# A change to a kernel

A Trainium2 kernel in raw Bass. Each change is traced through the code before it is run; then its result is given, and at the end why.

## The inputs

From the reference program:

~~~python
D_MODEL = 1024
BATCH = 1
SEQ = 256
DEPTH = 2
HEAD_DIM = 64
BLOCK = 128
A_HEADS = 8
A_KV_HEADS = 2
WINDOW = 128
B_HEADS = 8
FOX_BIAS_INIT = 3.0
C_HEADS = 8
IDX_HEADS = 4
IDX_DIM = 64
DSA_TOPK_MAX = 256
D_HEADS = 8
MLA_Q_RANK = 256
MLA_KV_RANK = 128
MLA_NOPE = 64
MLA_ROPE = 32
MLA_V = 64
ROPE_THETA = 10000.0
N_EXPERTS = 16
N_GROUPS = 4
EXPERTS_PER_GROUP = N_EXPERTS // N_GROUPS
TOPK_GROUPS = 1
TOPK_EXPERTS = 2
D_FF_EXPERT = 512
LN_EPS = 1e-5
RMS_EPS = 1e-6
ALPHA = (2 * DEPTH) ** 0.25
BETA = (8 * DEPTH) ** -0.25
N_EVEN = (DEPTH + 1) // 2
N_ODD = DEPTH // 2
MIX_WIDTH = A_HEADS * HEAD_DIM + B_HEADS * HEAD_DIM
EVEN_SIZES = (A_HEADS * HEAD_DIM, A_KV_HEADS * HEAD_DIM, A_KV_HEADS * HEAD_DIM,
              B_HEADS * HEAD_DIM, B_HEADS * HEAD_DIM, B_HEADS * HEAD_DIM, B_HEADS)
EVEN_VALUE_SLOTS = (2, 5)
ODD_VALUE_SLOTS = (2,)
N_SUB = 3
HALF_STEP = 0.5
D_FF = 2816
CONV_WIDTH = 4
EPS = 1e-6
LRU_WIDTH = D_MODEL
LRU_HEADS = 8
LRU_C = 8.0
def setup_inputs(seed=0):
    out = dict(first_inputs(seed))
    for name, value in second_inputs(seed + 1).items():
        if name != "x":
            out[name + "_2"] = value
    return out
def setup_inputs(seed=0):
    import zlib
    import numpy as np
    out = dict(_drawn_inputs(seed))
    spreads = {}
    factors = {'even_b_f': 40.008,
     'even_sinks': 2.713,
     'odd_q_norm': 8.0,
     'odd_kv_norm': 8.0,
     'lru_ba_2': 8.0,
     'lru_bx_2': 8.0,
     'ssd_conv_b_2': 3.327,
     'ssd_d_2': 3.231,
     'mlstm_conv_b_2': 2.97,
     'mlstm_norm_g_2': 2.886,
     'mlstm_skip_2': 4.309}
    for name, (base, spread) in spreads.items():
        noise = np.random.default_rng([zlib.crc32(name.encode()), seed]).standard_normal(out[name].shape)
        drawn = base * np.exp(spread * noise) if base else spread * noise
        out[name] = jnp.asarray(drawn.astype(out[name].dtype))
    for name, factor in factors.items():
        out[name] = (out[name] * factor).astype(out[name].dtype)
    return out
~~~

## The kernel

This version passes the check below. Parts that the changes do not touch are left out, as marked.

~~~python
from contextlib import ExitStack
import numpy as np
import concourse.bass as bass
from concourse import mybir
ALU = mybir.AluOpType
ACT = mybir.ActivationFunctionType
F32 = mybir.dt.float32
F32R = mybir.dt.float32r
AX = mybir.AxisListType
P = 128
T = 256
TT = T // P
D = 1024
KD = D // P
HD = 64
MW = P + T
NEG = -1.0e30
SLOTS = 2
SLOT = 6 * D
FG = 256
CH = FG // P
# ... lines 22 to 26 left out
FFN_G = DFF // FG
ALPHA = 4.0 ** 0.25
LN_EPS, EPS = 1e-5, 1e-6
# ... lines 30 to 35 left out
C_ID, C_NEGW, C_NEGC, C_CAUS, C_TRIT, C_BD, C_COS, C_SIN, C_TIE, NCONST = np.cumsum(
# ... lines 37 to 39 left out
        self.name, self.kind, self.n, self.u, self.cb, self.ub, self.v2, self.me = name, kind, n, u, cb, ub, v2, me
# ... lines 41 to 43 left out
        self.pieces, self.used, self.n_proj, self.before, self.direct = [], [], 0, None, None
class Head:
    def __init__(self, kind, h, dk, scale, at, q, k, v):
        self.kind, self.h, self.dk, self.scale, self.at, self.q, self.k, self.v = kind, h, dk, scale, at, q, k, v
# ... lines 48 to 73 left out
    at, out = 0, {}
# ... lines 75 to 86 left out
        src = w.rearrange("(k p) n -> p k n", p=P)
# ... lines 88 to 94 left out
        r.n_proj = len(r.pieces)
    def output(r, w):
        src = w.rearrange("(k p) n -> p k n", p=P)
# ... lines 98 to 103 left out
        r.wb, r.pb, r.sb = used, pieces, splits
# ... lines 105 to 145 left out
        if r.kind in ("even", "moe", "odd"):
# ... lines 147 to 149 left out
    for r, after in zip(work, work[1:]):
        after.before = r
    for r, after in zip(plan, plan[1:]):
        r.scaled_by_pool = r.kind in ("even", "moe", "odd") and after.kind in ("even", "moe", "odd")
    return items, plan, v2
def program(nc, a, out):
    items, plan, v2_end = make_plan(a)
    with ExitStack() as ctx:
        sems = {}
        def S(name):
            if name not in sems:
                sems[name] = ctx.enter_context(nc.semaphore(name))
            return sems[name]
        def sb(name, shape, dt=F32):
# ... lines 164 to 166 left out
        XN = sb("XN", [P, TT, D])
        XT = sb("XT", [P, KD, T])
        ROWB = sb("ROWB", [P, 2, D])
        CON = sb("CON", [P, NCONST])
        COL = sb("COL", [P, ROW_TILES * P])
        MOD = sb("MOD", [P, 2, 72])
        MODA = sb("MODA", [P, 6, KD])
        MODG = sb("MODG", [P, 6, KD])
        ONES = sb("ONES", [P, T])
# ... lines 176 to 180 left out
        BF = sb("BF", [16, 8])
        WQKV = sb("WQKV", [P, 3, 16, 4])
        WGT = sb("WGT", [P, 6, 2, 8, 4])
        ST = sb("ST", [P, 192])
        NAR = 16128
        WGH, WGL = (sb(n, [P, 2, 2 * KD * P], F32R) for n in ("WGH", "WGL"))
# ... lines 187 to 192 left out
        PS = ctx.enter_context(nc.psum_tensor("PS", [P, 8, 512], F32))
        PSY = PS[:, 0:4, :].rearrange("p (t h) n -> p t (h n)", t=TT)
        ID = CON[:, C_ID:C_ID + P]
        def carve(at, *shape):
            n = int(np.prod(shape))
            assert at + n <= NAR, (at, n)
            v = AR[:, at:at + n]
            if len(shape) > 1:
                names = "abcd"[:len(shape)]
                v = v.rearrange(f"p ({' '.join(names)}) -> p {' '.join(names)}",
                                **{k: s for k, s in zip(names, shape)})
            return v
        def col(name, i=0, n=1):
            c = ROWS[name][0] + i
            return COL[:, c:c + n]
# ... lines 208 to 210 left out
            def c(self, ins):
                self.n += 1
                ins.then_inc(S(self.name), 1)
                self.e.wait_ge(S(self.name), self.n)
# ... lines 215 to 229 left out
        DQ = carve(A1, TT, 8, 96)
        DKV = carve(A1 + 1536, TT, 8, 128)
        DK = carve(A1 + 3584, TT, 8, 96)
        SELM = carve(A1 + 5120, MW)
        SCR = carve(A1 + 5120 + MW, MW)
        TMPS = carve(A1 + 5120 + 2 * MW, MW)
# ... lines 236 to 251 left out
        XL = carve(2048, 8, T)
        ZH = carve(4096, 8, T)
        XBC = carve(6144, 12, T)
        RAW = carve(9216, 2, T + 3)
        HWA = carve(9216 + 520, 8, P)
        HWX = carve(9216 + 520 + 1024, 8, P)
        H1 = carve(11784, 8, T)
        H2 = carve(11784 + 2048, 8, T)
        RG = XN[:, :, :].rearrange("p t (k d) -> p (t k) d", d=T)
        IG = XT
        AC = ROWB[:, 1, 0:T]
        DTR = ROWB[:, 1, T:2 * T]
        SPH = carve(11784 + 2048, 6, T)
# ... lines 265 to 279 stand in the diff
        block = ctx.enter_context(nc.Block())
        def units_of(name):
            out_ = []
            if name == "even":
# ... lines 284 to 288 left out
                for h in range(8):
                    out_.append(Head(kind="fox", h=h, dk=HD, scale=HD ** -0.5, at=512 + HD * h,
                                                q=TM[:, :, 768 + HD * h:768 + HD * h + HD],
                                                k=TM[:, :, 1280 + HD * h:1280 + HD * h + HD],
# ... lines 293 to 304 stand in the diff
        AFTER = {r.name: after for r, after in zip(work, work[1:])}
        HYB_TILES = [k for lo, hi in HYB_SPANS for k in range(lo // P, -(-hi // P))]
        TILE_OF = {r.name: [(p, j) for p in range(r.n_proj) for j in range(-(-r.pieces[p][3] // P))]
                   for r in plan if r.name in ("hyb", "mlstm")}
# ... lines 309 to 314 stand in the diff
            for j in range(per):
# ... lines 316 to 469 left out
                        pool.wait_ge(S("tile_out"), EV_BASE["hyb"] + HYB_TILES.index(2 * q + 1) + 1)
# ... lines 471 to 483 left out
        def _(pe):
# ... lines 485 to 507 left out
            def out_rows(r, half=0):
                for q in range(4):
                    out_piece(r, r.n_proj + 4 * half + q, 2 * q, r.sb + KD // 2 * (1 + half))
            def out_piece(r, p, k0, split):
                pe.wait_ge(S("piece_lo"), r.pb + p + 1)
                pe.wait_ge(S("x_low"), split + k0 // 2 + 1)
                _, hi, lo = piece(r, p)
                for k in range(2):
                    for t in range(TT):
                        for q, (x_, w_) in enumerate(((XTH, hi), (XTH, lo), (XTL, hi))):
                            for h in range(2):
                                ins = mm(PSY[:, t, 512 * h:512 * h + 512], x_[:, k0 + k, t * P:(t + 1) * P],
                                         w_[:, k, 512 * h:512 * h + 512], start=p == r.n_proj and k == 0 and q == 0,
                                         stop=p == len(r.pieces) - 1 and k == 1 and q == 2, skip_group_check=True)
                ins.then_inc(S("w_used"), 1)
# ... lines 523 to 546 left out
                    pe.wait_ge(S("tile_out"), EV_BASE[r.name] + f - banks + 1)
# ... lines 548 to 585 left out
                def values(i):
                    u, w, b = r.ub + i, units[i], i % 2
                    pe.wait_ge(S("pt"), u + 1)
                    if u >= 2:
                        pe.wait_ge(S("o"), u - 1)
                    mm(PS[:, 6 + b, 0:HD], PT[:, b, 0:P], w.v[:, 0, :], start=True, stop=True)
                    mm(PS[:, 6 + b, HD:2 * HD], PT[:, b, P:2 * P], w.v[:, 0, :], start=True, stop=False)
                    mm(PS[:, 6 + b, HD:2 * HD], PT[:, b, 2 * P:3 * P], w.v[:, 1, :], start=False, stop=True)\
                        .then_inc(S("o_ps"), 1)
# ... lines 595 to 746 left out
            def hyb(r):
                trn(r.u, XN)
                for f in range(37):
# ... lines 750 to 752 left out
                    if f == LRU_AT:
# ... lines 754 to 766 stand in the diff
                for m, src in enumerate((AC, DTR)):
                    for t in range(TT):
# ... lines 769 to 775 stand in the diff
                            ins = nc.tensor.transpose(PS[:, 4 + 2 * t + j, c * P:(c + 1) * P],
# ... lines 777 to 796 left out
                def head(h):
                    pe.wait_ge(S("mt"), h + 1)
                    if h % 2 == 0 and h >= 4:
                        pe.wait_ge(S("ys"), h // 2 - 1)
                    o = 64 * (h % 2)
                    b = 6 + (h // 2) % 2
                    mm(PS[o:o + 64, b, 0:T], RG_XD[:, 0, 64 * h:64 * h + 64], EH[:, h % 2, 0:T],
# ... lines 804 to 822 stand in the diff
                for f in range(32):
                    project_tile(r, f, 6)
# ... lines 825 to 833 stand in the diff
                            b = 2 + q % 4
# ... lines 835 to 852 stand in the diff
# ... lines 853 to 858 left out
                    if h >= 2:
                        pe.wait_ge(S("ym_read"), h - 1)
                    for t in range(TT):
                        for j in range(4):
                            ins = mm(PS[:, 2 + t, j * P:(j + 1) * P], XM[:, 4 * h + j, 3 + t * P:3 + (t + 1) * P],
                                     BD[:, 2, j, :], start=True, stop=True)
# ... lines 865 to 870 stand in the diff
                    mm(PS[:, 4, P:T], one, MR[0:4, 1, P:T], start=True, stop=True)
                    mm(PS[:, 4, T:MW], tri, ID, start=True, stop=False)
                    mm(PS[:, 4, T:MW], one, MR[0:4, 1, P:T], start=False, stop=True).then_inc(S("mspread"), 1)
# ... lines 874 to 879 left out
                def values(h):
                    pe.wait_ge(S("pm"), h + 1)
                    pe.wait_ge(S("v2"), 2 * (h + 1))
                    for t in range(TT):
                        for s in range(t + 1):
                            c0 = s * T if t == s else P
                            ins = mm(PS[:, 4, MW + t:MW + t + 1], PM[:, c0:c0 + P], ONES[:, 0:1],
                                     start=s == 0, stop=s == t)
                    for t in range(TT):
                        for s in range(t + 1):
                            c0 = s * T if t == s else P
                            ins = mm(PS[:, 6 + t, :], PM[:, c0:c0 + P], VM[:, s, :], start=s == 0, stop=s == t)
                    ins.then_inc(S("num_ps"), 1)
# ... lines 893 to 911 stand in the diff
                pe.wait_ge(S("qkv1"), q + 1)
                k = w * 16 + 4 * h + j
                at = 64 * (k // 8) + 4 * (k % 8)
                mm(PS[0:36, 0, 0:T], WGT[:, :, :, :, :].rearrange("p g m k e -> p (g m k e)")[:, at:at + 36], NQ[:, q % 8, :],
                   start=q == 0, stop=q == 47).then_inc(S("gadd"), 1)
            if plan[0].kind != "even":
                columns()
# ... lines 919 to 922 left out
        VAR, SD, RSTD, SSQ = ST[:, 28:30], ST[:, 30:32], ST[:, 32:34], ST[:, 34:36]
# ... lines 924 to 933 left out
        SPL = ST[:, 96:104]
        NSPL = ST[:, 104:112]
        SPA = [ST[:, 112 + 8 * i:120 + 8 * i] for i in range(5)]
        ENM = ST[:, 152:160].rearrange("p (t h) -> p t h", t=TT)
# ... lines 938 to 943 stand in the diff
# ... lines 944 to 946 left out
            def root(out_, in_):
                count["sqrt"] += 1
                act.wait_ge(S("var"), count["sqrt"])
                f(out_, in_, ACT.Sqrt).then_inc(S("sd"), 1)
            def softplus_exp(e, a_):
                count["sp"] += 1
                act.wait_ge(S("sp_a"), count["sp"])
                f(e, a_, ACT.Exp, scale=-1.0).then_inc(S("sp_e"), 1)
            def trn_out(r, u, mod=False, norm=False):
                for k in range(KD):
                    act.wait_ge(S("xt_ps"), 4 * u + k // 2 + 1)
                    src = PS[:, 4 + k // 2, (k % 2) * T:(k % 2 + 1) * T]
# ... lines 959 to 968 left out
            def squares(r):
                for t in range(TT):
                    act.wait_ge(S("xres"), TT * r.v2 + t + 1)
                    f(XN[:, t, :], X[:, t, :], ACT.Square, accum_out=SSQ[:, t:t + 1]).then_inc(S("ssq"), 1)
                root(SD, VAR)
                act.wait_ge(S("rstd"), r.v2 + 1)
                f(XN[:, 1, :], X[:, 1, :], ACT.Copy, scale=RSTD[:, 1:2]).then_inc(S("xn1"), 1)
            def high(r, p):
                if p >= len(r.pieces):
                    return
                n = r.pieces[p][0]
                act.wait_ge(S(f"w_land{n % SLOTS}"), 48 * (n // SLOTS + 1))
                if p >= 2:
                    act.wait_ge(S("w_used"), r.used[p - 2])
                elif r.cb:
                    act.wait_ge(S("gate_up"), r.cb)
                raw, hi, _ = piece(r, p)
                f(hi, raw, ACT.Copy).then_inc(S("piece_hi"), 1)
# ... lines 987 to 1131 left out
                f(raw, PS[:, f_ % banks, 0:T], ACT.Copy).then_inc(S("tile_out"), 1)
            def tile_out(r, f_, dst, banks):
                act.wait_ge(S("w_used"), r.wb + f_ + 1)
                f(dst, PS[:, f_ % banks, 0:T], ACT.Copy).then_inc(S("tile_out"), 1)
            def hyb(r):
# ... lines 1137 to 1141 left out
                for f_, k in enumerate(HYB_TILES):
# ... lines 1143 to 1155 left out
                    elif k == 36:
                        act.wait_ge(S("w_used"), r.wb + f_ + 1)
                        act.wait_ge(S("small_load"), 16 * N_SMALL)
                        f(SPH[0:16, 4, :], PS[0:16, f_ % 6, 0:T], ACT.Identity, bias=BF[0:16, 1:2]).then_inc(S("tile_out"), 1)
# ... lines 1160 to 1164 left out
                    if f_ == 8:
                        softplus_exp(SPA[1], SPA[0])
# ... lines 1167 to 1182 stand in the diff
                        .then_inc(S("gelu_tanh"), 1)
                for h in range(16):
                    act.wait_ge(S("spread"), h + 1)
                    if h >= 2:
                        act.wait_ge(S("head_ps"), h - 1)
# ... lines 1188 to 1213 stand in the diff
                gate_row_out(r)
                for f_ in range(32):
                    if f_ < 16:
                        tap(r, f_, XM[:, f_, 3:], 6, XC[:, f_, :], "mlstm_conv_w_2", "mlstm_conv_b_2", 16, f_)
                    else:
# ... lines 1219 to 1239 stand in the diff
                    else:
                        act.wait_ge(S("kq_ps"), h)
                        act.wait_ge(S("num_ps"), h)
# ... lines 1243 to 1258 stand in the diff
                prepare(AFTER[r.name])
            def final():
                for t in range(TT):
                    act.wait_ge(S("xres"), TT * v2_end + t + 1)
                    f(XN[:, t, :], X[:, t, :], ACT.Square, accum_out=SSQ[:, t:t + 1]).then_inc(S("ssq"), 1)
# ... lines 1264 to 1270 left out
        def _(dve):
# ... lines 1272 to 1275 left out
            def mark():
                marks[0] += 1
                return V.memset(MARKS[0:1, marks[0]:marks[0] + 1], 0.0)
            def ts(out_, in_, s1, s2=None, o1=ALU.mult, o2=None):
                return V.tensor_scalar(out_, in_, s1, s2, o1, o2) if o2 is not None else \
                    V.tensor_scalar(out_, in_, s1, s2, o1)
            def tt(out_, x_, y_, op=ALU.mult):
                return V.tensor_tensor(out_, x_, y_, op)
            def stt(out_, x_, s, y_, o1, o2):
                return V.scalar_tensor_tensor(out=out_, in0=x_, scalar=s, in1=y_, op0=o1, op1=o2)
            def root(rstd, sd):
                count["var"] += 1
                mark().then_inc(S("var"), 1)
                dve.wait_ge(S("sd"), count["var"])
                c(V.reciprocal(rstd, sd))
# ... lines 1291 to 1306 left out
            def low(r, p):
                if p >= len(r.pieces):
                    return
                dve.wait_ge(S("piece_hi"), r.pb + p + 1)
                raw, hi, lo = piece(r, p)
                tt(lo, raw, hi.bitcast(F32), ALU.subtract).then_inc(S("piece_lo"), 1)
# ... lines 1313 to 1317 left out
            def split_tiles(n, k0, src):
                V.tensor_copy(XTH[:, k0:k0 + 2, :], src).then_inc(S("x_high"), 1)
                dve.wait_ge(S("x_high"), n + 1)
                tt(XTL[:, k0:k0 + 2, :], src, XTH[:, k0:k0 + 2, :].bitcast(F32), ALU.subtract).then_inc(S("x_low"), 1)
# ... lines 1322 to 1347 left out
            def squares(r=None):
                if r:
                    first_low(r, 0)
                count["ssq"] += 2
                dve.wait_ge(S("ssq"), count["ssq"])
                c(ts(VAR, SSQ, 1.0 / D, EPS, ALU.mult, ALU.add))
                root(RSTD, SD)
# ... lines 1355 to 1359 left out
            def diagonals(r):
                i = r.layer * 3 + r.sub
                c(tt(DG, bc(ID.unsqueeze(1), (P, KD, P)), bc(MODG[:, i, :].unsqueeze(2), (P, KD, P))))
                mark().then_inc(S("diag"), 1)
            def residual_gate(r):
                dve.wait_ge(S("row"), r.v2 + 1)
                dve.wait_ge(S("w_used"), r.we)
                for t in range(TT):
# ... lines 1368 to 1374 stand in the diff
                        u, w, b = r.ub + i - 2, units[i - 2], i % 2
# ... lines 1376 to 1380 left out
                        tt(XN[:, :, w.at:w.at + HD], PS[:, 6 + b, 0:2 * HD].rearrange("p (t d) -> p t d", t=TT),
                           bc(RC[:, b, :].unsqueeze(2), (P, TT, HD))).then_inc(S("o"), 1)
                    if i < n:
# ... lines 1384 to 1408 left out
                                c(ins)
# ... lines 1410 to 1415 stand in the diff
                        if u >= 2:
# ... lines 1417 to 1457 left out
            def odd(r):
# ... lines 1459 to 1472 left out
                mark().then_inc(S("cqn"), 1)
                c(ts(WI, TMO[:, :, 960:964], 1.0 / 16))
                for h in range(4):
                    dve.wait_ge(S("dots"), h + 1)
                    for t, (c0, c1) in enumerate(BLK):
                        dst = SCR if h == 0 else TMPS
                        c(ts(dst[:, c0:c1], PS[:, 4 + h, c0:c1], 0.0, WI[:, t, h:h + 1], ALU.max, ALU.mult))
# ... lines 1480 to 1494 stand in the diff
                    rope(DQ[:, t, :, 64:80], DQ[:, t, :, 80:96], DQ[:, t, :, 64:80], DQ[:, t, :, 80:96],
# ... lines 1496 to 1500 left out
                dve.wait_ge(S("dkv"), 1)
# ... lines 1502 to 1508 stand in the diff
                for p in range(r.n_proj, len(r.pieces)):
# ... lines 1510 to 1640 left out
            def hyb(r):
# ... lines 1642 to 1646 left out
                for f_, k in enumerate(HYB_TILES):
# ... lines 1648 to 1651 left out
                        dve.wait_ge(S("tile_out"), EV_BASE["hyb"] + f_ + 1)
                        conv4(XL[:, k - 8, :], RAW[:, k % 2, :], "lru_conv_w_2", "lru_conv_b_2", 8, k - 8, "conv")
                    if 24 <= k < 36:
                        dve.wait_ge(S("tile_out"), EV_BASE["hyb"] + f_ + 1)
                        conv4(XBC[:, k - 24, :], RAW[:, k % 2, :], "ssd_conv_w_2", "ssd_conv_b_2", 12, k - 24, "conv")
                    if f_ == 8:
# ... lines 1658 to 1661 left out
                        mark().then_inc(S("spl"), 1)
                    if f_ == DT_AT + 1:
                        dve.wait_ge(S("row_ps"), r.v2 + 1)
                        dve.wait_ge(S("a_exp"), 1)
                        c(ts(BF[0:16, 5:6], BF[0:16, 5:6], -1.0))
                        dve.wait_ge(S("tile_out"), EV_BASE["hyb"] + DT_AT + 1)
                        softplus(DTR[0:16, :], SPH[0:16, 4, :], *[SPH[0:16, k_, :] for k_ in range(4)])
# ... lines 1669 to 1679 stand in the diff
                        c(tt(IG[:, :, :], IG[:, :, :], XL))
                    if f_ == LRU_AT + 15:
                        dve.wait_ge(S("sd"), count["var"])
# ... lines 1683 to 1696 stand in the diff
                dve.wait_ge(S("acd"), 1)
# ... lines 1698 to 1708 left out
                def ys(k):
# ... lines 1710 to 1739 stand in the diff
                c(V.memset(XM[:, :, 0:3], 0.0))
                split_x(r)
                diagonals(r)
                for k in range(16):
                    if k % 2 == 0:
                        low(r, k // 2 + 2)
                    dve.wait_ge(S("tile_out"), EV_BASE["mlstm"] + k + 1)
                    conv4(XC[:, k, :], XM[:, k, :], "mlstm_conv_w_2", "mlstm_conv_b_2", 16, k, "mconv")
                dve.wait_ge(S("mconv"), 16)
# ... lines 1749 to 1792 stand in the diff
                        diag(5 + h)
                    dve.wait_ge(S("num_ps"), h + 1)
                    dve.wait_ge(S("enm"), 1)
                    den = PS[:, 4, MW:MW + 2]
                    c(ts(DEN, den, -1.0))
                    tt(DEN, DEN, den, ALU.max).then_inc(S("den_read"), 1)
                    dve.wait_ge(S("den_read"), h + 1)
# ... lines 1800 to 1809 left out
                    mark().then_inc(S("hn"), 1)
# ... lines 1811 to 1813 left out
                    dve.wait_ge(S("zm"), 1)
# ... lines 1815 to 1821 stand in the diff
# ... lines 1822 to 1824 left out
                for q in range(4):
                    low(r, r.n_proj + q + 2)
                    dve.wait_ge(S("w_used"), r.used[r.n_proj + q])
# ... lines 1828 to 1863 left out
~~~

## The check

Each version is built for the chip and then run in the instruction-level simulator with its race detector on. The run must end, and the outputs must be finite and agree with the reference within bounds. A version can fail by a data race, a semaphore race, a deadlock, NaN or inf, wrong values, a read of memory that it has not written, or a refusal by the build. The simulator fills memory that was never written with NaN and refuses most reads of bytes that still belong to an earlier tile. The race detector takes semaphore waits and drains, with what follows from them, as order. Queue order serves between TensorE's matmuls and transposes, except in the row-tile case below; on another engine it does not order a compute instruction's write after an earlier compute instruction's read, whatever the distance. It also counts as data races, when nothing orders them, two engines on one PSUM bank and 32-partition quadrant, reads included; two matmuls from different row tiles of one tiling mode into one bank and quadrant; and two Pool instructions in which different Q7 cores both read or both write the same 16 partitions, the cores being counted from each operand's start partition. A wait on an engine's compute instruction covers its earlier compute instructions. Most reads of SBUF or PSUM bytes last written under another tensor's name are refused, padding included.

## Change 1, to the kernel above

~~~diff
--- before.py
+++ after.py
@@ -265,15 +265,16 @@
         EH = carve(11784, 2, MW)
         CBM = carve(11784 + 2 * MW, 2, MW)
         ACD = carve(11784 + 4096, 64)
-        H2_RS = carve(11784, 2, T)
+        H2_RS = carve(11784 + 2048, 2, T)
         XM = carve(0, 16, T + 3)
         ZM = carve(4144, 16, T)
         XC = carve(8240, 16, T)
         BD = carve(12336, 3, 4, P)
+        BDS = [BD, XN[:, :, :].rearrange("p t d -> p (t d)")[:, 0:12 * P].rearrange("p (w j n) -> p w j n", w=3, j=4)]
         EM = carve(13872, MW)
         PM = carve(13872 + MW, MW)
         MR = carve(13872 + 2 * MW, 4, T)
-        SPX = XN[:, :, :].rearrange("p t (k d) -> p (t k) d", d=T)
+        SPX = [XN[0:4, 1, i * T:(i + 1) * T] for i in range(4)] + [EM[0:4, 0:T], PM[0:4, 0:T]]
         NQ = XT
         VM = XN[:, 0, :].rearrange("p (t d) -> p t d", t=TT)
         HN = XN[:, 1, :].rearrange("p (t d) -> p t d", t=TT)
@@ -293,12 +294,12 @@
                                                 v=TM[:, :, 1792 + HD * h:1792 + HD * h + HD]))
             else:
                 for h in range(8):
+                    out_.append(Head(kind="mla", h=h, dk=96, scale=96 ** -0.5, at=512 + HD * h,
+                                                q=DQ[:, :, h, :], k=DK[:, :, h, :], v=DKV[:, :, h, HD:2 * HD]))
+                for h in range(8):
                     out_.append(Head(kind="dsa", h=h, dk=HD, scale=HD ** -0.5, at=HD * h,
                                                 q=TMO[:, :, HD * h:HD * h + HD], k=TMO[:, :, 512:576],
                                                 v=TMO[:, :, 576:640]))
-                for h in range(8):
-                    out_.append(Head(kind="mla", h=h, dk=96, scale=96 ** -0.5, at=512 + HD * h,
-                                                q=DQ[:, :, h, :], k=DK[:, :, h, :], v=DKV[:, :, h, HD:2 * HD]))
             return out_
         BLK = [(0, P), (P, MW)]
         work = [r for r in plan if r.kind != "mod"]
@@ -309,6 +310,7 @@
         DT_AT = HYB_TILES.index(36)
         EV_BASE = {"hyb": 0, "mlstm": 37 if any(r.name == "hyb" for r in plan) else 0}
         LRU_AT = 12
+        NORMED_BANK = (2, 2, 2, 4)
         RG_XD = XN
         def run_turns(eng, total, per, body):
             n = (total - 2) // per
@@ -754,13 +756,14 @@
                         pe.wait_ge(S("lru_load"), 32)
                         pe.wait_ge(S("conv"), 8)
                         pe.wait_ge(S("row"), r.v2 + 1)
-                        for i in range(8):
-                            b = 6 + i % 2
-                            if i >= 2:
-                                pe.wait_ge(S("lru_gates"), 2 * (i - 1))
-                            mm(PS[:, b, 0:T], HWA[:, i, :], XL[:, i, :], start=True, stop=True)
-                            mm(PS[:, b, T:2 * T], HWX[:, i, :], XL[:, i, :], start=True, stop=True)\
-                                .then_inc(S("lru_ps"), 1)
+                    if LRU_AT <= f < LRU_AT + 8:
+                        i = f - LRU_AT
+                        b = 6 + i % 2
+                        if i >= 2:
+                            pe.wait_ge(S("lru_gates"), 2 * (i - 1))
+                        mm(PS[:, b, 0:T], HWA[:, i, :], XL[:, i, :], start=True, stop=True)
+                        mm(PS[:, b, T:2 * T], HWX[:, i, :], XL[:, i, :], start=True, stop=True)\
+                            .then_inc(S("lru_ps"), 1)
                 pe.wait_ge(S("lru_gates"), 16)
                 pe.wait_ge(S("tile_out"), EV_BASE["hyb"] + 37)
                 pe.wait_ge(S("ssd_rows"), 1)
@@ -769,7 +772,7 @@
                         ins = nc.tensor.transpose(PS[:, 1, 32 * m + 16 * t:32 * m + 16 * t + 16],
                                                   src[0:16, t * P:(t + 1) * P], ID[0:16, 0:16])
                 ins.then_inc(S("acd_ps"), 1)
-                pe.wait_ge(S("xbc"), 1)
+                pe.wait_ge(S("xbc"), 3)
                 for t in range(TT):
                     for j in range(2):
                         for c in range(4):
@@ -804,19 +807,27 @@
                        start=True, stop=False)
                     mm(PS[o:o + 64, b, P:T], RG_XD[:, 1, 64 * h:64 * h + 64], EH[:, h % 2, T:MW],
                        start=False, stop=True).then_inc(S("head_ps"), 1)
+                def squares(g):
+                    pe.wait_ge(S("sq"), g + 1)
+                    for j in range(4):
+                        ins = mm(PS[:, 4, 0:T], ONES[:, 0:P], XBC[:, 4 * g + j, :], start=j == 0, stop=j == 3)
+                    ins.then_inc(S("sq_ps"), 1)
+                def lru_out(q):
+                    out_piece(r, r.n_proj + q, 2 * q, r.sb + KD // 2)
                 for h in range(18):
+                    if h == 12:
+                        pe.wait_ge(S("eh"), 2 * 11)
+                        squares(0)
+                        lru_out(2)
+                        pe.wait_ge(S("sq_out"), 1)
                     if h < 16:
                         spread(h)
                     if h >= 2:
                         head(h - 2)
-                    if h >= 4 and h % 3 == 1 and h < 16:
-                        q = h // 3 - 1
-                        out_piece(r, r.n_proj + q, 2 * q, r.sb + KD // 2)
-                pe.wait_ge(S("sq"), 1)
-                for g in range(2):
-                    for j in range(4):
-                        ins = mm(PS[:, 4 + g, 0:T], ONES[:, 0:P], XBC[:, 4 * g + j, :], start=j == 0, stop=j == 3)
-                    ins.then_inc(S("sq_ps"), 1)
+                    if h in (5, 8):
+                        lru_out((h - 5) // 3)
+                lru_out(3)
+                squares(1)
                 out_rows(r, 1)
             def mlstm(r):
                 trn(r.u, XN)
@@ -825,9 +836,9 @@
                     if f == 1:
                         gate_row(r)
                 pe.wait_ge(S("tile_out"), EV_BASE["mlstm"] + 32)
-                pe.wait_ge(S("xc"), 1)
                 for h in range(4):
                     pe.wait_ge(S("bd"), h + 1)
+                    pe.wait_ge(S("xc"), h + 1)
                     for w in range(3):
                         for j in range(4):
                             q = (h * 3 + w) * 4 + j
@@ -835,18 +846,19 @@
                             if q >= 4:
                                 pe.wait_ge(S("qkv1"), q - 3)
                             src = XM[:, 4 * h + j, 3:] if w == 2 else XC[:, 4 * h + j, :]
-                            mm(PS[:, b, 0:T], BD[:, w, j, :], src, start=True, stop=True).then_inc(S("qkv1_ps"), 1)
+                            mm(PS[:, b, 0:T], BDS[h % 2][:, w, j, :], src, start=True, stop=True).then_inc(S("qkv1_ps"), 1)
                             if q >= 2:
                                 gates_add(q - 2)
                 gates_add(46)
                 gates_add(47)
-                pe.wait_ge(S("gtok_in"), 1)
-                for m in range(2):
-                    for t in range(TT):
-                        ins = nc.tensor.transpose(PS[:, 2, 8 * m + 4 * t:8 * m + 4 * t + 4],
-                                                  MR[0:4, 2 + m, t * P:(t + 1) * P], ID[0:4, 0:4])
-                ins.then_inc(S("gtok_ps"), 1)
-                pe.wait_ge(S("gtok"), 1)
+                def gates_by_token():
+                    pe.wait_ge(S("gtok_in"), 1)
+                    for m in range(2):
+                        for t in range(TT):
+                            ins = nc.tensor.transpose(PS[:, 6, 8 * m + 4 * t:8 * m + 4 * t + 4],
+                                                      MR[0:4, 2 + m, t * P:(t + 1) * P], ID[0:4, 0:4])
+                    ins.then_inc(S("gtok_ps"), 1)
+                    pe.wait_ge(S("gtok"), 1)
                 def scores(h):
                     pe.wait_ge(S("bd"), 4 + h + 1)
                     for w in range(2):
@@ -865,6 +877,8 @@
                         ins.then_inc(S("v2_ps"), 1)
                     if h:
                         pe.wait_ge(S("den_read"), h)
+                    if h == 0:
+                        gates_by_token()
                     one, tri = bc(ID[0:4, h:h + 1], (4, P)), CON[:, C_CAUS:C_CAUS + P]
                     mm(PS[:, 4, 0:P], tri, ID, start=True, stop=False)
                     mm(PS[:, 4, 0:P], one, MR[0:4, 1, 0:P], start=False, stop=True)
@@ -893,19 +907,24 @@
                 def normed(h):
                     pe.wait_ge(S("hn"), h + 1)
                     pe.wait_ge(S("v2"), 2 * min(h + 2, 4))
+                    b = NORMED_BANK[h]
                     for j in range(4):
                         for t in range(TT):
-                            ins = nc.tensor.transpose(PS[:, 2 + j // 2, (j % 2) * T + t * P:(j % 2) * T + (t + 1) * P],
+                            ins = nc.tensor.transpose(PS[:, b + j // 2, (j % 2) * T + t * P:(j % 2) * T + (t + 1) * P],
                                                       HN[:, t, j * P:(j + 1) * P], ID)
                     ins.then_inc(S("hn_ps"), 1)
                 scores(0)
-                for h in range(4):
+                for h in range(3):
                     values(h)
-                    if h < 3:
-                        scores(h + 1)
+                    scores(h + 1)
                     normed(h)
-                pe.wait_ge(S("ym_read"), 4)
-                out_rows(r)
+                values(3)
+                pe.wait_ge(S("ym_read"), 3)
+                for q in range(4):
+                    out_piece(r, r.n_proj + q, 2 * q, r.sb + KD // 2)
+                    if q == 1:
+                        pe.wait_ge(S("den_read"), 4)
+                        normed(3)
                 out_rows(r, 1)
             def gates_add(q):
                 h, w, j = q // 12, q // 4 % 3, q % 4
@@ -938,6 +957,7 @@
         GTOK = ST[:, 160:176].rearrange("p (m t h) -> p m t h", m=2, t=TT)
         DEN = ST[:, 176:178]
         M8 = ST[:, 178:186]
+        M8B = ST[:, 104:112]
         @block.scalar
         def _(act):
             L = Lane(act, "act")
@@ -1167,16 +1187,16 @@
                     if f_ == DT_AT + 1:
                         f(BF[0:16, 5:6], BF[0:16, 2:3], ACT.Exp).then_inc(S("a_exp"), 1)
                         softplus_exp(SPH[0:16, 1, :], SPH[0:16, 0, :])
-                    if f_ == LRU_AT:
-                        lru_gates()
-                    if f_ == LRU_AT + 2:
-                        lru_decay()
-                    if f_ == LRU_AT + 11:
+                    if LRU_AT <= f_ < LRU_AT + 8:
+                        lru_gates(f_ - LRU_AT)
+                    if f_ == LRU_AT + 12:
                         root(RG, RG)
-                    if k == 31:
+                    if k == 1:
+                        f(ZH, ZH, ACT.Silu).then_inc(S("zsilu"), 1)
                         act.wait_ge(S("conv"), 20)
-                        f(XBC, XBC, ACT.Silu).then_inc(S("xbc"), 1)
-                        f(ZH, ZH, ACT.Silu).then_inc(S("zsilu"), 1)
+                    if k in (3, 5, 7):
+                        xbc = XBC[:, 4 * (k // 2 - 1):4 * (k // 2), :]
+                        f(xbc, xbc, ACT.Silu).then_inc(S("xbc"), 1)
                 for q in range(4):
                     act.wait_ge(S("gelu_step"), 3 * q + 3)
                     f(H2[:, 2 * q:2 * q + 2, :], H2[:, 2 * q:2 * q + 2, :], ACT.Tanh, scale=0.7978845608028654)\
@@ -1188,26 +1208,26 @@
                     for t, (c0, c1) in enumerate(((0, T), (T, MW))):
                         f(EH[:, h % 2, c0:c1], PS[:, 4 + h % 2, c0:c1], ACT.Exp,
                           bias=ACD[:, 16 * t + h:16 * t + h + 1]).then_inc(S("eh"), 1)
-                    if h >= 4 and h % 3 == 1 and h < 16:
-                        high(r, r.n_proj + h // 3 + 1)
-                root(H2_RS, H2_RS)
+                    if h in (7, 10):
+                        high(r, r.n_proj + h // 3)
+                    if h == 14:
+                        high(r, r.n_proj + 4)
+                root(H2_RS[:, 0, :], H2_RS[:, 0, :])
+                high(r, r.n_proj + 5)
+                root(H2_RS[:, 1, :], H2_RS[:, 1, :])
                 for p in range(r.n_proj + 4, len(r.pieces)):
                     high(r, p + 2)
                 prepare(AFTER[r.name])
-            def lru_gates():
-                for i in range(8):
-                    act.wait_ge(S("lru_ps"), i + 1)
-                    b = 6 + i % 2
-                    f(RG[:, i, :], PS[:, b, 0:T], ACT.Sigmoid, bias=col("lru_ba_2", i)).then_inc(S("lru_gates"), 1)
-                    f(IG[:, i, :], PS[:, b, T:2 * T], ACT.Sigmoid, bias=col("lru_bx_2", i)).then_inc(S("lru_gates"), 1)
-            def lru_decay():
-                act.wait_ge(S("spl"), 1)
-                act.wait_ge(S("lru_gates"), 16)
-                for i in range(8):
-                    f(H1[:, i, :], RG[:, i, :], ACT.Exp, scale=NSPL[:, i:i + 1])
-                for i in range(8):
-                    c(f(RG[:, i, :], RG[:, i, :], ACT.Tanh, scale=SPL[:, i:i + 1]))
-                f(ST[0:1, 94:95], ST[0:1, 96:97], ACT.Copy).then_inc(S("lru_at"), 1)
+            def lru_gates(i):
+                act.wait_ge(S("lru_ps"), i + 1)
+                b = 6 + i % 2
+                f(RG[:, i, :], PS[:, b, 0:T], ACT.Sigmoid, bias=col("lru_ba_2", i)).then_inc(S("lru_gates"), 1)
+                f(IG[:, i, :], PS[:, b, T:2 * T], ACT.Sigmoid, bias=col("lru_bx_2", i)).then_inc(S("lru_gates"), 1)
+                if i == 0:
+                    act.wait_ge(S("spl"), 1)
+                act.wait_ge(S("lru_gates"), 2 * i + 1)
+                f(H1[:, i, :], RG[:, i, :], ACT.Exp, scale=NSPL[:, i:i + 1])
+                f(RG[:, i, :], RG[:, i, :], ACT.Tanh, scale=SPL[:, i:i + 1]).then_inc(S("lru_at"), 1)
             def mlstm(r):
                 squares(r)
                 trn_out(r, r.u, True)
@@ -1219,21 +1239,18 @@
                         tile_out(r, f_, ZM[:, f_ - 16, :], 6)
                     if f_ % 2 == 1:
                         high(r, (f_ + 1) // 2 + 1)
-                    if f_ == 27:
-                        act.wait_ge(S("mconv"), 16)
-                        f(XC, XC, ACT.Silu).then_inc(S("xc"), 1)
-                act.wait_ge(S("tile_out"), EV_BASE["mlstm"] + 32)
-                f(ZM, ZM, ACT.Silu).then_inc(S("zm"), 1)
+                    if f_ in (21, 24, 27, 30):
+                        h = (f_ - 21) // 3
+                        act.wait_ge(S("mconv"), 4 * h + 4)
+                        f(XC[:, 4 * h:4 * h + 4, :], XC[:, 4 * h:4 * h + 4, :], ACT.Silu).then_inc(S("xc"), 1)
                 for q in range(48):
                     act.wait_ge(S("qkv1_ps"), q + 1)
                     if q >= 8:
                         act.wait_ge(S("gadd"), q - 7)
                     f(NQ[:, q % 8, :], PS[:, 2 + q % 4, 0:T], ACT.Copy).then_inc(S("qkv1"), 1)
                 act.wait_ge(S("gadd"), 48)
-                f(SPX[0:4, 4, :], PS[32:36, 0, 0:T], ACT.Copy).then_inc(S("f_row"), 1)
-                softplus_exp(SPX[0:4, 1, :], SPX[0:4, 0, :])
-                act.wait_ge(S("gtok"), 1)
-                f(ENM, GTOK[:, 1, :, :], ACT.Exp, scale=-1.0).then_inc(S("enm"), 1)
+                f(SPX[4], PS[32:36, 0, 0:T], ACT.Copy).then_inc(S("f_row"), 1)
+                softplus_exp(SPX[1], SPX[0])
                 for h in range(4):
                     if h == 0:
                         act.wait_ge(S("gadd"), 48)
@@ -1243,16 +1260,21 @@
                     for q in range(8):
                         act.wait_ge(S("qk2_ps"), 8 * h + q + 1)
                         f(NQ[:, q, :], PS[:, q % 2, 0:T], ACT.Copy).then_inc(S("qk2"), 1)
+                    if h:
+                        root(SD, VAR)
                     for t in range(TT):
                         act.wait_ge(S("v2_ps"), 2 * h + t + 1)
                         if h == 0:
-                            act.wait_ge(S("v_free"), 1)
+                            act.wait_ge(S("gadd"), 48)
                         f(VM[:, t, :], PS[:, 2 + t, :], ACT.Copy).then_inc(S("v2"), 1)
+                    if h == 0:
+                        act.wait_ge(S("gtok"), 1)
+                        f(ENM, GTOK[:, 1, :, :], ACT.Exp, scale=-1.0).then_inc(S("enm"), 1)
                     act.wait_ge(S("mspread"), h + 1)
                     for t, (c0, c1) in enumerate(((0, T), (T, MW))):
                         f(EM[:, c0:c1], PS[:, 4, c0:c1], ACT.Exp, bias=GTOK[:, 0, t, h:h + 1]).then_inc(S("em_exp"), 1)
-                    if h:
-                        root(SD, VAR)
+                    if h == 0:
+                        f(ZM, ZM, ACT.Silu).then_inc(S("zm"), 1)
                 root(SD, VAR)
                 for p in range(r.n_proj, len(r.pieces)):
                     high(r, p + 2)
@@ -1368,7 +1390,7 @@
                     c(tt(XN[:, t, :], PSY[:, t, :], ROWB[:, 0, :]))
                     tt(X[:, t, :], X[:, t, :], XN[:, t, :], ALU.add).then_inc(S("xres"), 1)
                 dve.wait_ge(S("xres"), TT * (r.v2 + 2))
-            def attention(r, units):
+            def attention(r, units, beside=None):
                 n = len(units)
                 for i in range(n + 2):
                     if i >= 2:
@@ -1410,6 +1432,8 @@
                         if w.kind == "window":
                             ins = ts(NM[:, b, :], NM[:, b, :], NSINK[:, w.h:w.h + 1], None, ALU.min)
                         ins.then_inc(S("nm"), 1)
+                    if beside:
+                        beside(i)
                     if 1 <= i <= n:
                         u, b = r.ub + i - 1, (i - 1) % 2
                         dve.wait_ge(S("pt_ps"), u + 1)
@@ -1480,15 +1504,9 @@
                     if h:
                         c(tt(SCR, SCR, TMPS, ALU.add))
                 c(tt(SCR, SCR, CON[:, C_CAUS:C_CAUS + MW], ALU.add))
-                for c0, c1 in BLK:
-                    for _k in range(8):
-                        c(V.max(M8, SCR[:, c0:c1]))
-                        c(V.match_replace(SCR[:, c0:c1], M8, SCR[:, c0:c1], -3.0e38))
-                c(ts(SELM, SCR, -2.0e38, None, ALU.is_le))
-                c(ts(SELM, SELM, 1.0, -NEG, ALU.subtract, ALU.mult))
                 mark().then_inc(S("dsa"), 1)
                 dve.wait_ge(S("dq"), 1)
-                s4 = [SCR[:, 128 * i:128 * i + 128] for i in range(3)] + [TMPS[:, 0:128]]
+                s4 = [SELM[:, 128 * i:128 * i + 128] for i in range(3)] + [TMPS[:, 0:128]]
                 for t in range(TT):
                     cos = CON[:, C_COS + 16 * t:C_COS + 16 * t + 16]
                     sin = CON[:, C_SIN + 16 * t:C_SIN + 16 * t + 16]
@@ -1502,7 +1520,16 @@
                 c(V.tensor_copy(DK[:, 0, :, 0:64], DKV[:, 0, :, 0:64]))
                 c(V.tensor_copy(DK[:, 1, :, 0:64], DKV[:, 1, :, 0:64]))
                 mark().then_inc(S("mla_ready"), 1)
-                attention(r, units_of("odd"))
+                def select(i):
+                    if i < 8:
+                        for b, (c0, c1) in enumerate(BLK):
+                            m8 = M8[:, 0:8] if b == 0 else M8B
+                            c(V.max(m8, SCR[:, c0:c1]))
+                            c(V.match_replace(SCR[:, c0:c1], m8, SCR[:, c0:c1], -3.0e38))
+                    if i == 7:
+                        c(ts(SELM, SCR, -2.0e38, None, ALU.is_le))
+                        c(ts(SELM, SELM, 1.0, -NEG, ALU.subtract, ALU.mult))
+                attention(r, units_of("odd"), select)
                 for t in range(TT):
                     mark().then_inc(S(f"xn{t}"), 1)
                 split_x(r, True)
@@ -1669,11 +1696,10 @@
                         c(ts(SPH[0:16, 4, :], DTR[0:16, :], BF[0:16, 5:6]))
                         c(V.tensor_tensor_scan(AC[0:16, :], ONES[0:16, :], SPH[0:16, 4, :], 0.0, ALU.mult, ALU.add))
                         mark().then_inc(S("ssd_rows"), 1)
-                    if f_ == LRU_AT + 7:
-                        dve.wait_ge(S("lru_at"), 1)
-                        c(ts(H2, RG, 1.0, None, ALU.add))
-                        c(V.reciprocal(H2, H2))
-                        c(stt(RG, RG, 2.0, H2, ALU.mult, ALU.mult))
+                    if f_ == LRU_AT + 8:
+                        dve.wait_ge(S("lru_at"), 8)
+                        c(tt(H2, H1, H1))
+                        c(stt(RG, H2, 1.0, RG, ALU.add, ALU.mult))
                         count["var"] += 1
                         mark().then_inc(S("var"), 1)
                         mark().then_inc(S("h2_free"), 1)
@@ -1683,14 +1709,13 @@
                         c(tt(IG[:, :, :], IG[:, :, :], RG))
                         for i in range(8):
                             c(V.tensor_tensor_scan(XL[:, i, :], H1[:, i, :], IG[:, i, :], 0.0, ALU.mult, ALU.add))
-                for k in range(0, KD, 2):
-                    dve.wait_ge(S("gelu_tanh"), k // 2 + 1)
+                def gelu(q):
+                    k = 2 * q
+                    dve.wait_ge(S("gelu_tanh"), q + 1)
                     g, h_ = GA[:, k:k + 2, :], H2[:, k:k + 2, :]
                     c(stt(h_, h_, 1.0, g, ALU.add, ALU.mult))
                     c(stt(g, h_, 0.5, XL[:, k:k + 2, :], ALU.mult, ALU.mult))
-                    if k == 0:
-                        dve.wait_ge(S("w_used"), r.used[r.n_proj - 1])
-                    split_tiles(r.sb + KD // 2 + k // 2, k, g)
+                    split_tiles(r.sb + KD // 2 + q, k, g)
                 dve.wait_ge(S("acd_ps"), 1)
                 c(ts(ACD[:, 0:32], PS[:, 1, 0:32], -1.0))
                 V.tensor_copy(ACD[:, 32:64], PS[:, 1, 32:64]).then_inc(S("acd"), 1)
@@ -1710,30 +1735,47 @@
                     dve.wait_ge(S("head_ps"), 2 * k + 2)
                     stt(XBC[:, k, :], XBC[:, k, :], SSDD[:, k:k + 1], PS[:, 6 + k % 2, 0:T], ALU.mult, ALU.add)\
                         .then_inc(S("ys"), 1)
+                def gated(g):
+                    dve.wait_ge(S("ys"), 4 * (g + 1))
+                    dve.wait_ge(S("zsilu"), 1)
+                    z, y = ZH[:, 4 * g:4 * g + 4, :], XBC[:, 4 * g:4 * g + 4, :]
+                    c(tt(z, z, y))
+                    tt(y, z, z).then_inc(S("sq"), 1)
+                def mean_square(g):
+                    dve.wait_ge(S("sq_ps"), g + 1)
+                    ts(H2_RS[:, g, :], PS[:, 4, 0:T], 1.0 / 512, EPS, ALU.mult, ALU.add).then_inc(S("sq_out"), 1)
+                    dve.wait_ge(S("sq_out"), g + 1)
                 for h in range(17):
                     if h < 16:
                         dve.wait_ge(S("eh"), 2 * (h + 1))
                         tt(EH[:, h % 2, :], EH[:, h % 2, :], CBM[:, h // 8, :]).then_inc(S("mt"), 1)
-                    if h >= 4 and h % 3 == 1 and h < 16:
-                        low(r, r.n_proj + h // 3 + 1)
+                    if h in (2, 4, 6, 8):
+                        gelu(h // 2 - 1)
+                    if h in (7, 10):
+                        low(r, r.n_proj + h // 3)
                     if h >= 3 and h % 2 == 1:
                         ys((h - 3) // 2)
+                    if h == 9:
+                        gated(0)
+                    if h == 11:
+                        mean_square(0)
+                    if h == 14:
+                        low(r, r.n_proj + 4)
                 ys(7)
-                dve.wait_ge(S("ys"), 8)
-                dve.wait_ge(S("zsilu"), 1)
-                c(tt(ZH, ZH, XBC[:, 0:8, :]))
-                c(tt(XBC[:, 0:8, :], ZH, ZH))
-                mark().then_inc(S("sq"), 1)
-                for g in range(2):
-                    dve.wait_ge(S("sq_ps"), g + 1)
-                    c(ts(H2_RS[:, g, :], PS[:, 4 + g, 0:T], 1.0 / 512, EPS, ALU.mult, ALU.add))
-                root(H2_RS, H2_RS)
-                for k in range(8):
-                    c(stt(ZH[:, k, :], ZH[:, k, :], col("ssd_norm_g_2", k), H2_RS[:, k // 4, :], ALU.mult, ALU.mult))
-                    if k % 2 == 1:
-                        split_tiles(r.sb + KD + k // 2, k - 1, ZH[:, k - 1:k + 1, :])
-                for p in range(r.n_proj + 4, len(r.pieces)):
-                    low(r, p + 2)
+                gated(1)
+                def normed(g):
+                    root(H2_RS[:, g, :], H2_RS[:, g, :])
+                    for k in range(4 * g, 4 * g + 4):
+                        c(stt(ZH[:, k, :], ZH[:, k, :], col("ssd_norm_g_2", k), H2_RS[:, g, :], ALU.mult, ALU.mult))
+                        if k % 2 == 1:
+                            dve.wait_ge(S("w_used"), r.used[r.n_proj + k // 2])
+                            split_tiles(r.sb + KD + k // 2, k - 1, ZH[:, k - 1:k + 1, :])
+                normed(0)
+                mean_square(1)
+                low(r, r.n_proj + 5)
+                normed(1)
+                low(r, r.n_proj + 6)
+                low(r, r.n_proj + 7)
                 residual_gate(r)
             def mlstm(r):
                 begin(r)
@@ -1749,44 +1791,45 @@
                 def diag(n):
                     h = n % 4
                     dve.wait_ge(S("small_load"), 16 * N_SMALL)
-                    if n >= 1:
-                        dve.wait_ge(S("qkv1_ps"), 12 * min(n, 4))
+                    bd = BDS[n % 2] if n < 4 else BD
+                    if 2 <= n <= 4:
+                        dve.wait_ge(S("qkv1_ps"), 12 * (n - 1))
                     if n >= 5:
                         dve.wait_ge(S("v2_ps"), 2 * (n - 4))
                     for w in range(3):
                         for j in range(4):
-                            ins = tt(BD[:, w, j, :].rearrange("p (n o) -> p n o", o=4),
+                            ins = tt(bd[:, w, j, :].rearrange("p (n o) -> p n o", o=4),
                                      bc(WQKV[:, w, 4 * h + j, :].unsqueeze(1), (P, 32, 4)),
                                      CON[:, C_BD:C_BD + 128].rearrange("p (n o) -> p n o", o=4))
                             if (w, j) != (2, 3):
                                 c(ins)
                     ins.then_inc(S("bd"), 1)
+                diag(0)
+                diag(1)
                 for p in range(10, r.n_proj + 2):
                     low(r, p)
-                for h in range(4):
-                    diag(h)
+                for n in range(2, 5):
+                    diag(n)
                 dve.wait_ge(S("gadd"), 48)
                 F_, NMR, G_, MR_ = (MR[0:4, k, :] for k in range(4))
-                x_ = SPX[0:4, 4, :]
+                x_ = SPX[4]
                 dve.wait_ge(S("f_row"), 1)
                 c(ts(x_, x_, -1.0, BF[0:4, 4:5], ALU.mult, ALU.subtract))
-                softplus(SPX[0:4, 5, :], x_, *[SPX[0:4, k, :] for k in range(4)])
-                c(ts(SPX[0:4, 5, :], SPX[0:4, 5, :], -1.0))
-                c(V.tensor_tensor_scan(F_, ONES[0:4, :], SPX[0:4, 5, :], 0.0, ALU.mult, ALU.add))
+                softplus(SPX[5], x_, *SPX[0:4])
+                c(ts(SPX[5], SPX[5], -1.0))
+                c(V.tensor_tensor_scan(F_, ONES[0:4, :], SPX[5], 0.0, ALU.mult, ALU.add))
                 c(stt(G_, PS[0:4, 0, 0:T], BF[0:4, 3:4], F_, ALU.add, ALU.subtract))
                 c(V.tensor_tensor_scan(x_, ONES[0:4, :], G_, 0.0, ALU.mult, ALU.max))
                 c(tt(MR_, F_, x_, ALU.add))
                 c(ts(NMR, x_, -1.0))
                 mark().then_inc(S("gtok_in"), 1)
-                mark().then_inc(S("v_free"), 1)
                 dve.wait_ge(S("gtok_ps"), 1)
-                V.tensor_copy(GTOK.rearrange("p m t h -> p (m t h)"), PS[:, 2, 0:16]).then_inc(S("gtok"), 1)
+                V.tensor_copy(GTOK.rearrange("p m t h -> p (m t h)"), PS[:, 6, 0:16]).then_inc(S("gtok"), 1)
                 dve.wait_ge(S("gtok"), 1)
                 def probs(h):
                     dve.wait_ge(S("em_exp"), 2 * (h + 1))
                     dve.wait_ge(S("kq_ps"), h + 1)
                     stt(PM, PS[:, 5, 0:MW], 512 ** -0.5, EM, ALU.mult, ALU.mult).then_inc(S("pm"), 1)
-                diag(4)
                 probs(0)
                 for h in range(4):
                     if h < 3:
@@ -1815,7 +1858,8 @@
                     for j in range(4):
                         k = 4 * h + j
                         c(ts(XC[:, k, :], XC[:, k, :], col("mlstm_skip_2", k)))
-                        c(stt(XC[:, k, :], PS[:, 2 + j // 2, (j % 2) * T:(j % 2 + 1) * T], col("mlstm_norm_g_2", k),
+                        c(stt(XC[:, k, :], PS[:, NORMED_BANK[h] + j // 2, (j % 2) * T:(j % 2 + 1) * T],
+                              col("mlstm_norm_g_2", k),
                               XC[:, k, :], ALU.mult, ALU.add))
                         c(tt(ZM[:, k, :], ZM[:, k, :], XC[:, k, :]))
                     mark().then_inc(S("ym_read"), 1)
~~~

### Trace

1. Hunks in order.
 - H2_RS moves to 13832; BDS adds a second block-diagonal buffer in XN; SPX becomes a list of XN, EM and PM rows.
 - Odd heads run mla before dsa. NORMED_BANK is added.
 - PE hyb: LRU matmuls are spread over f 12..19, and `xbc` counts to 3. `squares(g)` uses bank 4 and the `lru_out` pieces move.
 - PE mlstm: `xc` is waited per head, BDS alternates, `gates_by_token` moves into `scores(0)` on bank 6, and the `normed` banks and order change.
 - M8B = ST[:, 104:112].
 - ACT: gates, decay, Silu and root are rescheduled.
 - DVE: `select` runs beside attention; the LRU formula, `gelu`, `gated`, `mean_square` and `diag` change; `v_free` is dropped.

2. BDS and `diag`. BDS[1] covers XN[:,0,:] and XN[:,1,0:512]. `diag(0)` and `diag(1)` need no consumer wait. n=2 refills BD after `qkv1_ps` 12 (head 0 done), n=3 refills BDS[1] after 24, and n=4 refills BD after 36. Head h reads `BDS[h % 2]`. PE's transposes of XN precede the `tile_out` counts that DVE has already waited for. VM and SPX[0:2] reuse those bytes after `gadd` 48, which follows PE's last read of BDS[1]. All buffers keep their tensor name.

3. SPX[4] and SPX[5] lie in EM and PM. Could EM be overwritten while x_ is live? ACT's EM exponentials wait `mspread`, which PE posts after `pe.wait_ge(S("gtok"), 1)`, after DVE's `gtok_in`. That closes it. `*SPX[0:4]` passes four rows.

4. LRU arithmetic. With a = e^-x and t = tanh x, the old 2t/(1+t) equals 1-a², and the new (a²+1)t is also 1-e^-2x. DVE waits `lru_at` 8, one increment per Tanh. i=2 on PE waits `lru_gates` 2, and i=7 waits 12; ACT supplies these at f_=12 and f_=17. On ACT, Exp reads RG[i] and Tanh then rewrites RG[i] with no printed wait between them. The previous text had that unordered pair too, at i=0. The definition of `f` is left out, so this stays a minor doubt.

5. Does ZH's Silu, now ahead of `conv` 20, read its own queue's unfinished tile copies? HYB_SPANS is left out. PE's six-bank rotation makes `w_used` for tile f imply `tile_out` through f-6, so only ZH tiles close to k=1 would be exposed. The printed lines do not settle it.

6. hyb heads. `squares(0)` at h=12 waits `eh` 22, so ACT has read bank 4 for h=10. It then waits `sq` 1, which DVE posts at h=9 after `ys` 4 (`head_ps` 8, available from PE h=9). `mean_square(0)` at DVE h=11 needs `sq_ps` 1; PE issues that before it waits `sq_out` 1. There is no cycle, and spread(12) writes bank 4 only after DVE's read. `lru_out` 0, 1, 2 at h=5, 8, 12 use gelu 0, 1, 2 from DVE h=2, 4, 6. `high` at h=7 waits piece n_proj (PE h=5), at h=10 piece n_proj+1 (h=8), and at h=14 piece n_proj+2 (h=12). `squares(1)` waits `sq` 2, after DVE has seen `eh` 32, so bank 4 is clear.

7. The removed `w_used` wait before gelu's split: `gelu(0)` follows `acd_ps` and `eh` 6, both later than the projections on PE. Closed. The rewrite of XTH in `normed` waits `r.used[r.n_proj + k // 2]`. H2_RS occupies H2[:, 0:2], last read by `gelu(0)` at h=2.

8. odd. SCR survives the rope because s4 now uses SELM. `select` runs two max/replace pairs for i=0..7, the same eight rounds, and SELM is complete in iteration 7, before unit 8, the first dsa head. M8B shares bytes with NSPL, a value of another sublayer. The lines applying SELM and those waiting on `dsa` are left out.

9. mlstm bank 0. The gate sums accumulate there: `mm(PS[0:36, 0, 0:T], ...)`, last at q=47. Their readers are ACT, `f(SPX[4], PS[32:36, 0, 0:T], ACT.Copy)`, and DVE, `c(stt(G_, PS[0:4, 0, 0:T], ...))`. DVE's read comes after `f_row`, the softplus exchange and a scan.

10. Who writes bank 0 next? `scores(0)` runs directly after `gates_add(47)`. Its projections feed ACT's `f(NQ[:, q, :], PS[:, q % 2, 0:T], ACT.Copy)` after `qk2_ps`, so q=0 lands in PS[:, 0, 0:T]. The six lines with the matmul itself are left out, but this reader fixes the bank and columns.

11. What orders that write after the two reads? Previously `pe.wait_ge(S("gtok"), 1)` stood before `scores(0)`, and `gtok` follows G_ on DVE, which itself follows `f_row`. Now `gates_by_token()` is called only at `if h == 0:` after the v2 matmuls, so the q=0 write precedes it. The printed wait at entry is `pe.wait_ge(S("bd"), 4 + h + 1)`, that is `bd` 5. DVE posts that in `for n in range(2, 5)`, before `dve.wait_ge(S("gadd"), 48)` and so before G_. `qkv1` 48 covers ACT's NQ copies, which precede the `f_row` copy. Neither wait covers either read.

12. Could the left-out lines hold the order? They are unchanged. Buffer-reuse waits on `qk2` would concern later q, and for q=0 no `qk2` exists yet. ACT's own `qk2` copies come after `f_row` and the softplus exponential, so q=2 may be held behind ACT, but q=0 is not. Nothing printed holds it.

13. Consequence. PE writes all 128 partitions of bank 0 while ACT reads partitions 32..35 and DVE reads 0..3 of the same columns. The Trainium skill's PSUM page says two engines on one bank and quadrant at once raise a collision, and that the hardware does not arbitrate. Here the sums can also be overwritten before G_ is formed.

14. Remaining places. Bank 6 for `gtok_ps` is free until `values(0)`, which needs `pm` 1, after DVE's `gtok` copy. VM's `gadd` 48 wait covers BDS[1]. `normed(3)` writes banks 4 and 5 after `den_read` 4. PM for head 3 was consumed from bank 5 before `num_ps`, and PSY holds banks 0..3, so the move to bank 4 is sound.

15. Weighing. Steps 9 to 13 give an unordered PE write against an ACT and a DVE read of bank 0 on every schedule. Wrong gate values could follow, but the detector would meet the race first. The doubts of steps 4 and 5 are weaker and of the same class. The forecast is a data race in PSUM bank 0 at the start of `scores(0)`.

Verdict before the run: it fails with a data race (chance of passing: 6 in 100).

### Result

The version failed with a data race.

~~~text
PsumBankConflict: PSUM bank conflict (core 0): Activation READ(PS) and the earlier PE WRITE(PS) both use PSUM bank 0, partitions 32-63, and nothing orders them: the earlier instruction is PE instruction #15505 and engine Activation is only synchronized with PE instructions through #15504.
Prior Instruction I-13645 :  PE Matmult wait:S[bd]>=5 out=[dt.float32@PS_set:[[4096, 128], [1, 256]]] in=[dt.float32@AR_set+8240:[[16128, 128], [1, 256]], dt.float32@AR_set+12336:[[16128, 128], [1, 128]]] start_tensor_calc=True stop_tensor_calc=True tile_size=(128, 128) tile_position=(0, 0)  update:S[qk2_ps]++1
Current Instruction I-17294 : ACT Activation wait:S[gadd]>=48 out=[dt.float32@AR_set+13872:[[16128, 4], [1, 256]]] in=[dt.float32@PS_set+131072:[[4096, 4], [1, 256]], 0, 1, 0] func=ActivationFunctionType.Copy  update:S[f_row]++1
~~~

## Trying a fix

Steps 9 to 13 found this fault. PE I-13645, behind only `bd` 5, is the first `qk2_ps` matmul of `scores(0)`; ACT I-17294 is the `f_row` copy of PS[32:36, 0, 0:T]. PE must wait `gtok_in`, which also follows the DVE read for G_.

~~~diff
--- before.py
+++ after.py
@@ -914,4 +914,5 @@
                                                       HN[:, t, j * P:(j + 1) * P], ID)
                     ins.then_inc(S("hn_ps"), 1)
+                pe.wait_ge(S("gtok_in"), 1)
                 scores(0)
                 for h in range(3):
~~~

`gtok_in` is posted after `f_row` and after the completed G_ read, so both readers of bank 0 precede the first write. Its producers need only `gadd` 48, `qkv1_ps` 36 and the softplus exchange, all ahead of `scores(0)`, so no cycle appears. The transposes stay on bank 6 after the v2 matmuls. The remaining risk is a second fault hidden so far, in the rescheduled ACT work or in left-out lines. Chance of passing: 82 in 100.

The patched version passed the check.

The run confirms that the added wait cures the race in the check; the patched version was not run on a chip. It takes back the overlap of `scores(0)` with the gate arithmetic. With the banks, the reads and the order in `scores(0)` as they are, the part up to the `G_` read has to be given up, but the wait also holds PE for the scan, `MR_` and `NMR` after it, which do not read bank 0. That part is more order than needed, and the inner `gtok_in` wait becomes redundant. "behind only `bd` 5" omits `qkv1` 48; "must" is too strong, since a mark after `G_` would do; "need only" omits `small_load`, `piece_hi`, `mconv` and `f_row`.

## Why change 1 failed

The PSUM page and the message give the same rule: two engines on one bank and quadrant need order. Before the change, the `gtok` wait in front of `scores(0)` protected both reads of the gate sums, since `gtok` follows `G_`, which follows `f_row`. A chip would be exposed too: the page says such collisions are not arbitrated, and `G_` could read a projection of `scores(0)` as gate sums (not run).

The trace in hindsight. The forecast was right. Steps 9 to 13 hold, and step 11 decided the case. The message confirms step 10's inference about the left-out matmul: bank 0, 256 columns. It names the ACT pair; the DVE pair of steps 9 and 11 follows by the same argument but is not named. The doubts of steps 4 and 5, and the left-out `dsa` lines of step 8, rested on unseen code; the patched version keeps those lines, so the check accepts them. Step 14's order for banks 4 and 5 stands there too.

To carry over. When a wait is moved later on the TensorE queue, list each PSUM bank and 32-partition quadrant that the instructions now ahead of it write, and find for every ACT or DVE read or write there that the moved wait covered another wait that still orders it.
